# A change to a kernel

A Trainium2 kernel in Tile for eight cores. Each change is traced through the code before it is run; then its result is given, and at the end why.

## The inputs

From the reference program:

~~~python
D_MODEL = 1024
BATCH = 1
SEQ = 1024
DEPTH = 1
CTX_LEN = 256
GRID_W = 64
POOL_WIDTH = D_MODEL
POOL_GROUPS = 4
POOL_GROUP_DIM = POOL_WIDTH // POOL_GROUPS
POOL_WINDOWS = (2, 4, 8, 16)
N_HEADS = 16
QK_NOPE = 128
QK_ROPE = 64
V_DIM = 128
Q_LORA = 256
KV_LORA = 128
MLA_WIDTH = N_HEADS * V_DIM
ROPE_THETA = 10000.0
Q_BLOCK = 128
NORM_EPS = 1e-6
IN_SPLITS = (POOL_WIDTH, POOL_WIDTH, Q_LORA, KV_LORA + QK_ROPE, MLA_WIDTH, D_MODEL, D_MODEL)
IN_WIDTH = sum(IN_SPLITS)
kernel_name = "hybrid_pool_mla_prefix_dit_block"
_drawn_inputs = setup_float32
def setup_float32(seed: int = 0) -> dict:
    key = jax.random.key(0)
    ks = jax.random.split(key, 20)
    f32 = jnp.float32
    n = lambda k, shape, s: jax.random.normal(k, shape, f32) * s
    return {
        "x": n(ks[0], (BATCH, SEQ, D_MODEL), 1.0),
        "c": n(ks[1], (BATCH, D_MODEL), 1.0),
        "ctx": n(ks[2], (BATCH, CTX_LEN, D_MODEL), 1.0),
        "c_ctx": n(ks[3], (D_MODEL,), 1.0),
        "ada_w": n(ks[4], (DEPTH, D_MODEL, 3 * D_MODEL), D_MODEL ** -0.5),
        "ada_b": n(ks[5], (DEPTH, 3 * D_MODEL), 0.02),
        "norm_g": 1.0 + n(ks[6], (DEPTH, D_MODEL), 0.05),
        "w_in": n(ks[7], (DEPTH, D_MODEL, IN_WIDTH), D_MODEL ** -0.5),
        "b_gate": n(ks[8], (DEPTH, 2 * D_MODEL), 0.02),
        "w_pool": n(ks[9], (DEPTH, POOL_GROUPS, POOL_GROUP_DIM, POOL_GROUP_DIM), POOL_GROUP_DIM ** -0.5),
        "pool_scale": 1.0 + n(ks[10], (DEPTH, POOL_WIDTH), 0.1),
        "q_norm_g": 1.0 + n(ks[11], (DEPTH, Q_LORA), 0.05),
        "w_qb": n(ks[12], (DEPTH, Q_LORA, N_HEADS * (QK_NOPE + QK_ROPE)), Q_LORA ** -0.5),
        "kv_norm_g": 1.0 + n(ks[13], (DEPTH, KV_LORA), 0.05),
        "w_kvb": n(ks[14], (DEPTH, KV_LORA, N_HEADS * (QK_NOPE + V_DIM)), KV_LORA ** -0.5),
        "w_proj_pool": n(ks[15], (DEPTH, POOL_WIDTH, D_MODEL), POOL_WIDTH ** -0.5),
        "w_proj_mla": n(ks[16], (DEPTH, MLA_WIDTH, D_MODEL), MLA_WIDTH ** -0.5),
        "w_out": n(ks[17], (DEPTH, D_MODEL, D_MODEL), D_MODEL ** -0.5),
        "final_g": 1.0 + n(ks[18], (D_MODEL,), 0.05),
    }
def setup_float32(seed=0):
    import zlib
    import numpy as np
    out = dict(_drawn_inputs(seed))
    spreads = {}
    factors = {'ctx': 8.0,
     'ada_b': 4.093,
     'norm_g': 2.679,
     'b_gate': 8.0,
     'q_norm_g': 8.0,
     'kv_norm_g': 8.0}
    for name, (base, spread) in spreads.items():
        noise = np.random.default_rng([zlib.crc32(name.encode()), seed]).standard_normal(out[name].shape)
        drawn = base * np.exp(spread * noise) if base else spread * noise
        out[name] = __import__('jax').numpy.asarray(drawn.astype(out[name].dtype))
    for name, factor in factors.items():
        out[name] = (out[name] * factor).astype(out[name].dtype)
    return out
def setup_inputs():
    return {k: jnp.asarray(v).astype(jnp.bfloat16) for k, v in setup_float32(0).items()}
~~~

## The kernel

This version passes the check below.

~~~python
import contextlib
import numpy as np
from concourse import mybir
import concourse.bass as bass
from concourse.libnrt import PhysicalAddress
from concourse.masks import make_identity
from concourse.replica_groups import get_dma_mask_from_physical, logical_to_physical_core_id
F32 = mybir.dt.float32
BF = mybir.dt.bfloat16
F16 = mybir.dt.float16
AF = mybir.ActivationFunctionType
ALU = mybir.AluOpType
AX = mybir.AxisListType
GROUPS = [list(range(8))]
SYNC = (mybir.DependencyClass.Sync, mybir.DependencyReason.DATA)
def input_shard_spec():
    cores = ("core_a", "core_b", "hbm")
    return {
        "ctx": (None, cores, None),
        "ada_w": (None, None, cores),
        "ada_b": (None, cores),
    }
def _tables():
    grid_w, half = 64, 32
    t_row = np.repeat(np.arange(16, dtype=np.float32), grid_w)
    t_col = np.tile(np.arange(grid_w, dtype=np.float32), 16)
    inv = (1.0 / (10000.0 ** (np.arange(0, half, 2, dtype=np.float32) / half))).astype(np.float32)
    ar, ac = t_row[:, None] * inv, t_col[:, None] * inv
    ang = np.concatenate([ar, ar, ac, ac], axis=-1)
    cos, sin = np.cos(ang), np.sin(ang)
    sgn = np.concatenate([-np.ones(16), np.ones(16), -np.ones(16), np.ones(16)]).astype(np.float32)
    tab = np.zeros((8, 128, 1040), np.float16)
    kt = np.concatenate([cos, sin * sgn], axis=1).astype(np.float32)
    tab[:, :, 0:128] = kt.reshape(8, 128, 128)
    for r in range(8):
        c = cos[r * 128:(r + 1) * 128].T
        s = sin[r * 128:(r + 1) * 128].T
        tab[r, :, 128:256] = np.concatenate([c, c], 0)
        tab[r, :, 256:384] = np.concatenate([s, s], 0)
    rot = np.zeros((128, 128), np.float16)
    for b in range(2):
        for seg in range(2):
            o = b * 64 + seg * 32
            for j in range(16):
                rot[o + 16 + j, o + j] = -1.0
                rot[o + j, o + 16 + j] = 1.0
    tab[:, :, 384:512] = rot
    t = np.arange(1024)
    for g, w in enumerate((2, 4, 8, 16)):
        n = np.clip(t + w // 2, 0, 1024) - np.clip(t - w // 2, 0, 1024)
        tab[:, :, 512 + g * 128:640 + g * 128] = (1.0 / n).reshape(8, 1, 128)
    tab[:, :, 1024:1040] = 1.0
    tab[0, :, 1024:1032] = 0.0
    tab[7, :, 1032:1040] = 0.0
    return tab
def kernel(tc, ins, outs):
    with contextlib.ExitStack() as es:
        E = mybir.EngineType
        es.enter_context(tc.manual_schedule(engines={E.PE, E.DVE, E.Activation, E.SP, E.Pool}))
        _body(tc, ins, outs, es)
def _body(tc, ins, outs, es):
    nc = tc.nc
    out = outs[0]
    d_tab = nc.inline_tensor(_tables(), name="t_tab")
    w_in = ins["w_in"][0].rearrange("(k p) c -> p k c", p=128)
    w_qb = ins["w_qb"][0].rearrange("(k p) c -> p k c", p=128)
    sb = es.enter_context(tc.sbuf_pool(name="sb", bufs=1))
    wp = es.enter_context(tc.sbuf_pool(name="wp", bufs=6))
    at = es.enter_context(tc.sbuf_pool(name="at", bufs=2))
    a1 = es.enter_context(tc.sbuf_pool(name="a1", bufs=1))
    psr = es.enter_context(tc.psum_pool(name="psr", bufs=1))
    es0 = contextlib.ExitStack()
    ps0 = es0.enter_context(tc.psum_pool(name="ps0", bufs=5))
    def s_tile(shape, dt, name):
        return ps0.tile(shape, dt, name=name, tag="s")
    vec = sb.tile([16, 128], BF, name="vec")
    vec1 = sb.tile([11, 128], BF, name="vec1")
    vec2 = sb.tile([11, 128], BF, name="vec2")
    def rows(ap):
        return ap.rearrange("(k p) -> k p", p=128)
    nc.gpsimd.dma_start(out=vec[0:8, :], in_=rows(ins["c"][0]))
    nc.gpsimd.dma_start(out=vec[8:16, :], in_=rows(ins["c_ctx"]))
    nc.scalar.dma_start(out=vec1[0:8, :], in_=rows(ins["norm_g"][0]))
    nc.scalar.dma_start(out=vec1[8:11, :], in_=rows(ins["ada_b"][0]))
    ada = wp.tile([128, 8, 384], BF, name="ada", tag="wch")
    ada_src = ins["ada_w"][0].rearrange("(k p) c -> p k c", p=128)
    nc.sync.dma_start(out=ada[:, 0:4, :], in_=ada_src[:, 0:4, :])
    nc.scalar.dma_start(out=ada[:, 4:8, :], in_=ada_src[:, 4:8, :])
    xh = sb.tile([48, 1024], BF, name="xh")
    pid = nc.sync.partition_id()
    xo = sb.tile([128, 1024], BF, name="xo")
    nc.sync.dma_start(out=xo[:], in_=ins["x"][0, bass.ds(pid * 128, 128), :])
    nc.sync.dma_start(out=xh[0:32, :], in_=ins["ctx"][0])
    xr = ins["x"][0].rearrange("(r p) d -> r p d", p=128)
    nc.sync.dma_start(out=xh[32:40, :], in_=xr[bass.ds((pid + 7) % 8, 1), 120:128, :].rearrange("r p d -> (r p) d"))
    nc.sync.dma_start(out=xh[40:48, :], in_=xr[bass.ds((pid + 1) % 8, 1), 0:8, :].rearrange("r p d -> (r p) d"))
    wqkv = wp.tile([128, 8, 448], BF, name="wqkv", tag="wch")
    nc.sync.dma_start(out=wqkv[:, 0:4, :], in_=w_in[:, 0:4, 2048:2496])
    nc.sync.dma_start(out=wqkv[:, 4:6, :], in_=w_in[:, 4:6, 2048:2496])
    ones_b = sb.tile([128, 128], BF, name="ones_b")
    nc.vector.memset(ones_b[:], 1.0)
    def po_alloc(shape, dt, name):
        return psr.tile(shape, dt, name=name, tag="po")
    def sm_alloc(shape, dt, name):
        return psr.tile(shape, dt, name=name, tag="sm")
    def dummies(n):
        pdm = psr.tile([128, 128], F32, name="pdm", tag="f")
        for _ in range(n):
            nc.tensor.matmul(pdm[:], lhsT=ones_b[:], rhs=ones_b[:], start=True, stop=True, skip_group_check=True)
    dummies(26)
    idb = sb.tile([128, 128], BF, name="idb")
    make_identity(nc, idb[:])
    mhalf = sb.tile([128, 4], F32, name="mhalf")
    nc.gpsimd.memset(mhalf[:], -0.5)
    warm = sb.tile([128, 1], F32, name="warm")
    nc.scalar.activation(warm[:], mhalf[:, 0:1], AF.Tanh)
    idh = sb.tile([128, 128], F16, name="idh")
    nc.vector.tensor_copy(idh[:], idb[:])
    st = sb.tile([128, 8], F32, name="st")
    nc.vector.memset(st[:], 1.0)
    s3 = sb.tile([128, 4], F32, name="s3")
    nc.vector.memset(s3[:], 1.0)
    ones_h = sb.tile([128, 128], F16, name="ones_h")
    nc.vector.memset(ones_h[:], 1.0)
    nc.gpsimd.dma_start(out=vec2[0:2, :], in_=rows(ins["q_norm_g"][0]))
    nc.gpsimd.dma_start(out=vec2[2:3, :], in_=rows(ins["kv_norm_g"][0]))
    nc.gpsimd.dma_start(out=vec2[3:11, :], in_=rows(ins["pool_scale"][0]))
    qrp = sb.tile([128, 16, 128], F16, name="qrp")
    cka = sb.tile([128, 10, 129], F16, name="cka")
    nc.gpsimd.memset(qrp[:], 0.0)
    nc.gpsimd.memset(cka[:, :, 128:129], 1.0)
    def rsqrt(dst, src, eps=1e-6):
        nc.gpsimd.tensor_scalar(src, src, eps, None, ALU.add)
        nc.gpsimd.tensor_tensor(dst, src, mhalf[:, 0:1], ALU.pow)
    pv = s_tile([128, 16], BF, "pv")
    nc.tensor.transpose(pv[:], vec[:], idb[0:16, 0:16])
    vc = sb.tile([128, 16], F32, name="vc")
    nc.vector.tensor_copy(vc[:], pv[:])
    th = sb.tile([128, 16], F32, name="th")
    nc.scalar.activation(th[:], vc[:], AF.Tanh, scale=0.5)
    nc.vector.tensor_scalar(th[:], th[:], 0.5, 0.5, ALU.mult, ALU.add)
    sc = sb.tile([128, 2, 8], F16, name="sc")
    nc.vector.tensor_tensor(sc[:].rearrange("p a k -> p (a k)"), th[:], vc[:], ALU.mult)
    dummies(8)
    pv1 = s_tile([128, 11], BF, "pv1")
    nc.tensor.transpose(pv1[:], vec1[:], idb[0:11, 0:11])
    vc1 = sb.tile([128, 11], F32, name="vc1")
    nc.vector.tensor_copy(vc1[:], pv1[:])
    pa = s_tile([128, 3, 2], F32, "pa")
    for hh in range(2):
        for i in range(3):
            for k in range(hh * 4, hh * 4 + 4):
                nc.tensor.matmul(pa[:, i, :], lhsT=ada[:, k, i * 128:(i + 1) * 128], rhs=sc[:, :, k],
                                 start=(k == 0 and i == 0), stop=(k == 7), skip_group_check=True)
    dummies(20)
    adm = sb.tile([128, 3, 2], F32, name="adm")
    junk = sb.tile([128, 1024], BF, name="junk")
    junk2 = sb.tile([128, 1024], BF, name="junk2")
    nc.vector.scalar_tensor_tensor(junk2[:, 0:512], xo[:, 0:512], 1.0 / 1024, xo[:, 0:512], ALU.mult, ALU.mult, accum_out=st[:, 4:5])
    adm_i = nc.vector.tensor_tensor(adm[:], pa[:], vc1[:, 8:11].unsqueeze(2).to_broadcast([128, 3, 2]), ALU.add)
    pv2 = s_tile([128, 11], BF, "pv2")
    nc.tensor.transpose(pv2[:], vec2[:], idb[0:11, 0:11])
    vc2 = sb.tile([128, 11], F32, name="vc2")
    ps_half = sb.tile([128, 8], F32, name="ps_half")
    nc.scalar.activation(junk[:, 512:1024], xo[:, 512:1024], AF.Square, scale=1.0 / 32, accum_out=st[:, 0:1])
    adg = sb.tile([128, 8, 6], F32, name="adg")
    with tc.collective(replica_groups=GROUPS, shared_outs=[adg[:]], sems=1) as cc:
        inc = cc.remote_dma_broadcast_einops(adg[:], adm[:].rearrange("p a b -> p (a b)"),
                                             remote_sem=cc.sems[0], repeat="R p f -> S p R f")
        nc.scalar.activation(junk2[0:48, 512:1024], xh[:, 512:1024], AF.Square, scale=1.0 / 32, accum_out=st[0:48, 1:2])
        nc.vector.scalar_tensor_tensor(st[:, 0:1], st[:, 0:1], 1e-6, st[:, 4:5], ALU.add, ALU.add)
        nc.gpsimd.tensor_tensor(st[:, 2:3], st[:, 0:1], mhalf[:, 0:1], ALU.pow)
        nc.vector.scalar_tensor_tensor(junk[0:48, 0:512], xh[:, 0:512], 1.0 / 1024, xh[:, 0:512], ALU.mult, ALU.mult, accum_out=st[0:48, 5:6])
        nc.vector.scalar_tensor_tensor(st[0:48, 1:2], st[0:48, 1:2], 1e-6, st[0:48, 5:6], ALU.add, ALU.add)
        nc.gpsimd.tensor_tensor(st[:, 3:4], st[:, 1:2], mhalf[:, 0:1], ALU.pow)
        cc.wait_inc(cc.sems[0], inc, acquire=[adg[:]])
    av = adg[:].rearrange("p r (i w) -> p (r i) w", w=2)
    dgh = sb.tile([48, 48], F16, name="dgh")
    dgx = sb.tile([128, 128], F16, name="dgx")
    nc.vector.tensor_scalar(dgx[:], idh[:], st[:, 2:3], None, ALU.mult)
    AB = sb.tile([128, 2, 8, 2], F32, name="AB")
    nc.vector.scalar_tensor_tensor(AB[:, 0], av[:, 8:16, :], 1.0,
                                   vc1[:, 0:8].unsqueeze(2).to_broadcast([128, 8, 2]), ALU.add, ALU.mult)
    nc.vector.tensor_copy(AB[:, 1], av[:, 0:8, :])
    pxo = []
    for ks in ((0, 1, 2), (3, 4, 5, 6), (7,)):
        t = s_tile([128, len(ks), 128], F32, "pxo") if len(ks) > 1 else psr.tile([128, 1, 128], F32, name="pxo7", tag="sm")
        for n, k in enumerate(ks):
            nc.tensor.matmul(t[:, n, :], lhsT=xo[:, k * 128:(k + 1) * 128], rhs=dgx[:], start=True, stop=True)
            pxo.append(t[:, n, :])
    def held(dma, src):
        tc.add_manual_dep(dma.ins, src.ins.name, mybir.DependencyInfo(*SYNC), reason="exchange goes first")
    held(nc.sync.dma_start(out=wqkv[:, 6:8, :], in_=w_in[:, 6:8, 2048:2496]), adm_i)
    tab = sb.tile([128, 1040], F16, name="tab")
    tab_src = d_tab[bass.ds(pid, 1)].rearrange("r p t -> (r p) t")
    nc.sync.dma_start(out=tab[:, 0:512], in_=tab_src[:, 0:512])
    wqbt, wkvt = [], []
    for g in range(4):
        t = sb.tile([128, 2, 768], BF, name=f"wqb{g}")
        wqbt.append(t)
        t = sb.tile([128, 1024], BF, name=f"wkv{g}")
        wkvt.append(t)
    def load_g(g, after=None):
        d1 = nc.sync.dma_start(out=wqbt[g][:], in_=w_qb[:, :, g * 768:(g + 1) * 768])
        d2 = nc.sync.dma_start(out=wkvt[g][:], in_=ins["w_kvb"][0][:, g * 1024:(g + 1) * 1024])
        if after is not None:
            held(d1, after)
    W = {}
    def load_w(nm, col, k0, dst=None, between=None):
        t = dst if dst is not None else wp.tile([128, 8, 512], BF, name="wch", tag="wch")
        src = ins[nm][0].rearrange("(k p) c -> p k c", p=128)[:, k0:k0 + 8, col:col + 512]
        for hh in range(2):
            nc.sync.dma_start(out=t[:, hh * 4:(hh + 1) * 4, :], in_=src[:, hh * 4:(hh + 1) * 4, :])
            if hh == 0 and between is not None:
                between()
        W[(nm, col, k0)] = t
    load_w("w_in", 2496, 0, between=lambda: load_g(0))
    qan = sb.tile([128, 256], F16, name="qan")
    qaT = sb.tile([128, 2, 128], F16, name="qaT")
    qnT = sb.tile([128, 16, 128], F16, name="qnT", tag="A")
    qtT = sb.tile([128, 16, 128], F16, name="qtT")
    wkT = sb.tile([128, 16, 128], BF, name="wkT", tag="G")
    wqr = sb.tile([128, 2, 16, 64], BF, name="wqr", tag="B")
    qraw = sb.tile([128, 8, 128], F16, name="qraw", tag="D")
    rtmp = sb.tile([128, 8, 128], F16, name="rtmp", tag="E")
    ctmp = sb.tile([128, 8, 128], F16, name="ctmp", tag="F")
    bg = sb.tile([16, 128], BF, name="bg")
    bgT = sb.tile([128, 16], F32, name="bgT")
    nc.sync.dma_start(out=tab[:, 512:1040], in_=tab_src[:, 512:1040])
    rot_t = tab[:, 384:512]
    nc.sync.dma_start(out=bg[:], in_=ins["b_gate"].rearrange("a (k p) -> (a k) p", p=128))
    def q0(g):
        hs = slice(g * 4, g * 4 + 4)
        for k in range(2):
            nc.gpsimd.tensor_copy(wqr[:, k, hs], wqbt[g][:, k, :].rearrange("p (h c) -> p h c", c=192)[:, :, 128:192])
    def qA(g, alloc, copy):
        pw = alloc([128, 4, 128], BF, "pw")
        for j in range(4):
            nc.tensor.transpose(pw[:, j, :], wkvt[g][:, j * 256:j * 256 + 128], idb[:])
        copy(wkT[:, g * 4:g * 4 + 4, :], pw[:])
    scratch, scratch_rd = [], []
    def qB(g, alloc, copy, js=range(4)):
        pn = alloc([128, len(js), 128], F32, "pn")
        for n, j in enumerate(js):
            for k in range(2):
                m = nc.tensor.matmul(pn[:, n, :], lhsT=wqbt[g][:, k, j * 192:j * 192 + 128], rhs=qaT[:, k, :],
                                 start=(k == 0), stop=(k == 1))
                scratch.append(m.ins)
        scratch_rd.append(copy(qnT[:, g * 4 + js[0]:g * 4 + js[-1] + 1, :], pn[:]))
    def qC(g, alloc, copy, js=range(2)):
        pr = alloc([128, len(js), 128], F32, "pr")
        for n, j in enumerate(js):
            for k in range(2):
                m = nc.tensor.matmul(pr[:, n, :], lhsT=wqr[:, k, g * 4 + 2 * j:g * 4 + 2 * j + 2, :].rearrange("p a c -> p (a c)"),
                                 rhs=qaT[:, k, :], start=(k == 0), stop=(k == 1))
                scratch.append(m.ins)
        scratch_rd.append(copy(qraw[:, g * 2 + js[0]:g * 2 + js[-1] + 1, :], pr[:]))
    def qD(g, alloc, copy, js=range(4)):
        pt = alloc([128, len(js), 128], F32, "pt")
        for n, j in enumerate(js):
            h = g * 4 + j
            nc.tensor.matmul(pt[:, n, :], lhsT=wkT[:, h, :], rhs=qnT[:, h, :], start=True, stop=True)
        copy(qtT[:, g * 4 + js[0]:g * 4 + js[-1] + 1, :], pt[:])
    def qE(g, alloc, act, js=range(2), defer=None):
        n = len(js)
        gs = slice(g * 2 + js[0], g * 2 + js[-1] + 1)
        prr = alloc([128, n, 128], F32, "prr")
        nc.tensor.matmul(prr[:], lhsT=rot_t, rhs=qraw[:, gs, :], start=True, stop=True)
        cosb = tab[:, 128:256].unsqueeze(1).to_broadcast([128, n, 128])
        sinb = tab[:, 256:384].unsqueeze(1).to_broadcast([128, n, 128])
        eng = nc.gpsimd if act else nc.vector
        eng.tensor_tensor(ctmp[:, gs, :], qraw[:, gs, :], cosb, ALU.mult)
        def fin_rope():
            if act:
                nc.scalar.copy(rtmp[:, gs, :], prr[:])
                eng.tensor_tensor(rtmp[:, gs, :], rtmp[:, gs, :], sinb, ALU.mult)
            else:
                eng.tensor_tensor(rtmp[:, gs, :], prr[:], sinb, ALU.mult)
            qv = qrp[:].rearrange("p (a two) t -> p a two t", two=2)
            eng.tensor_tensor(qv[0:64, gs, 0, :], ctmp[0:64, gs, :], rtmp[0:64, gs, :], ALU.add)
            eng.tensor_tensor(qv[64:128, gs, 1, :], ctmp[64:128, gs, :], rtmp[64:128, gs, :], ALU.add)
        if defer is None:
            fin_rope()
        else:
            defer.append(fin_rope)
    kall = sb.tile([128, 8, 320], F16, name="kall")
    with tc.collective(replica_groups=GROUPS, shared_outs=[kall[:]], sems=1) as cc:
        Dgs = []
        for hf in range(2):
            Dg = a1.tile([128, 4, 128], F16, name=f"Dg{hf}")
            for j in range(4):
                nc.gpsimd.tensor_scalar(Dg[:, j, :], idh[:], av[:, 16 + hf * 4 + j, 0:1], 0.5, ALU.mult, ALU.mult)
            Dgs.append(Dg)
        hx = sb.tile([128, 8, 176], F16, name="hx")
        tmpc = sb.tile([128, 8, 48], F32, name="tmpc")
        nc.vector.tensor_scalar(dgh[:], idh[0:48, 0:48], st[0:48, 3:4], None, ALU.mult)
        pxh = s_tile([128, 8, 48], F32, "pxh")
        for k in range(8):
            nc.tensor.matmul(pxh[:, k, :], lhsT=xh[:, k * 128:(k + 1) * 128], rhs=dgh[:], start=True, stop=True)
        for k in range(3):
            nc.vector.tensor_scalar(hx[:, k, 8:136], pxo[k], AB[:, 0, k, 0:1], AB[:, 1, k, 0:1], ALU.mult, ALU.add)
            if k == 1:
                nc.vector.tensor_tensor(tmpc[:, :, 0:32], pxh[:, :, 0:32], AB[:, 0, :, 1:2].to_broadcast([128, 8, 32]), ALU.mult)
                nc.vector.tensor_tensor(hx[:, :, 144:176], tmpc[:, :, 0:32], AB[:, 1, :, 1:2].to_broadcast([128, 8, 32]), ALU.add)
        for k in range(3, 8):
            nc.scalar.activation(hx[:, k, 8:136], pxo[k], AF.Identity, bias=AB[:, 1, k, 0:1], scale=AB[:, 0, k, 0:1])
        nc.vector.tensor_copy(vc2[:], pv2[:])
        nc.vector.tensor_tensor(tmpc[:, :, 32:48], pxh[:, :, 32:48], AB[:, 0, :, 0:1].to_broadcast([128, 8, 16]), ALU.mult)
        nc.vector.tensor_scalar(ps_half[:], vc2[:, 3:11], 0.5, None, ALU.mult)
        pq = s_tile([128, 192], F32, "pq")
        pc = s_tile([32, 192], F32, "pc")
        order = (0, 3, 1, 4, 5, 6, 7, 2)
        for n, k in enumerate(order):
            if n == 5:
                for kc in range(8):
                    nc.tensor.matmul(pc[:], lhsT=hx[:, kc, 144:176], rhs=wqkv[:, kc, 256:448], start=(kc == 0), stop=(kc == 7))
            nc.tensor.matmul(pq[:], lhsT=hx[:, k, 8:136], rhs=wqkv[:, k, 256:448], start=(n == 0), stop=(n == 7))
        pqq = s_tile([128, 256], F32, "pqq")
        def pqq_mm(ks):
            for k in ks:
                nc.tensor.matmul(pqq[:], lhsT=hx[:, k, 8:136], rhs=wqkv[:, k, 0:256], start=(k == 0), stop=(k == 7))
        pqq_mm(range(8))
        g0 = psr.tile([128, 4, 128], F32, name="pg", tag="f")
        g0_todo = [(k, j) for k in range(8) for j in range(4)]
        def gate0(n):
            for k, j in g0_todo[:n]:
                nc.tensor.matmul(g0[:, j, :], lhsT=W[("w_in", 2496, 0)][:, k, j * 128:(j + 1) * 128], rhs=hx[:, k, 8:136],
                                 start=(k == 0 and j == 0), stop=(k == 7), skip_group_check=True)
            del g0_todo[:n]
        gate0(8)
        pay = sb.tile([128, 256], F16, name="pay")
        payc = sb.tile([32, 256], F16, name="payc")
        r3 = sb.tile([128, 3], F32, name="r3")
        nc.scalar.activation(junk[0:32, 0:128], pc[:, 0:128], AF.Square, scale=128 ** -0.5, accum_out=s3[0:32, 1:2])
        nc.scalar.activation(junk[:, 0:128], pq[:, 0:128], AF.Square, scale=128 ** -0.5, accum_out=s3[:, 0:1])
        nc.vector.tensor_scalar(s3[:, 1:2], s3[:, 1:2], 1e-6, None, ALU.add)
        nc.gpsimd.tensor_tensor(r3[:, 1:2], s3[:, 1:2], mhalf[:, 0:1], ALU.pow)
        nc.vector.tensor_scalar(s3[:, 0:1], s3[:, 0:1], 1e-6, None, ALU.add)
        nc.gpsimd.tensor_tensor(r3[:, 0:1], s3[:, 0:1], mhalf[:, 0:1], ALU.pow)
        nc.scalar.copy(payc[:, 0:192], pc[:])
        nc.scalar.copy(payc[:, 192:256], payc[:, 128:192])
        t1 = sb.tile([128, 64], F32, name="t1")
        t2 = sb.tile([128, 64], F32, name="t2")
        kv4 = pq[:, 128:192].rearrange("p (s h j) -> p s h j", s=2, h=2)
        sn4 = tab[:, 64:128].rearrange("p (s h j) -> p s h j", s=2, h=2)
        t24 = t2[:].rearrange("p (s h j) -> p s h j", s=2, h=2)
        nc.vector.tensor_tensor(t1[:], pq[:, 128:192], tab[:, 0:64], ALU.mult)
        nc.vector.tensor_tensor(t24[:, :, 0, :], kv4[:, :, 1, :], sn4[:, :, 0, :], ALU.mult)
        nc.vector.tensor_tensor(t24[:, :, 1, :], kv4[:, :, 0, :], sn4[:, :, 1, :], ALU.mult)
        nc.vector.tensor_tensor(pay[:, 128:192], t1[:], t2[:], ALU.add)
        nc.vector.tensor_copy(pay[:, 192:256], pay[:, 128:192])
        nc.scalar.activation(junk[:, 0:256], pqq[:], AF.Square, scale=1.0 / 16, accum_out=s3[:, 2:3])
        nc.scalar.copy(pay[:, 0:128], pq[:, 0:128])
        nc.scalar.copy(qan[:], pqq[:])
        rsqrt(r3[:, 2:3], s3[:, 2:3])
        q0(0)
        dgc = sb.tile([32, 32], F16, name="dgc")
        nc.vector.tensor_scalar(dgc[:], idh[0:32, 0:32], r3[0:32, 1:2], None, ALU.mult)
        dgk = sb.tile([128, 128], F16, name="dgk")
        nc.vector.tensor_scalar(dgk[:], idh[:], r3[:, 0:1], None, ALU.mult)
        ppr = s_tile([128, 160], F32, "ppr")
        ppt = s_tile([128, 160], F32, "ppt")
        nc.tensor.matmul(ppr[:, 0:128], lhsT=pay[:, 128:256], rhs=idh[:], start=True, stop=True)
        nc.tensor.matmul(ppr[:, 128:160], lhsT=payc[:, 128:256], rhs=idh[0:32, 0:32], start=True, stop=True)
        nc.tensor.matmul(ppt[:, 0:128], lhsT=pay[:, 0:128], rhs=dgk[:], start=True, stop=True)
        nc.tensor.matmul(ppt[:, 128:160], lhsT=payc[:, 0:128], rhs=dgc[:], start=True, stop=True)
        mine = sb.tile([128, 2, 160], F16, name="mine")
        nc.scalar.copy(mine[:, 1, :], ppr[:])
        mine_i = nc.vector.tensor_scalar(mine[:, 0, :], ppt[:], vc2[:, 2:3], None, ALU.mult)
        inc = cc.remote_dma_broadcast_einops(kall[:], mine[:].rearrange("p a t -> p (a t)"),
                                             remote_sem=cc.sems[0], repeat="R p f -> S p R f")
        load_g(1, mine_i)
        dgq = sb.tile([128, 128], F16, name="dgq")
        nc.vector.tensor_scalar(dgq[:], idh[:], r3[:, 2:3], None, ALU.mult)
        gbc = sb.tile([128, 1024], F32, name="gbc")
        for hf in range(2):
            pgb = psr.tile([128, 512], F32, name="pgb", tag=("po", "sm")[hf])
            nc.tensor.matmul(pgb[:], lhsT=ones_h[:], rhs=Dgs[hf][:].rearrange("p a b -> p (a b)"), start=True, stop=True)
            nc.scalar.copy(gbc[:, hf * 512:(hf + 1) * 512], pgb[:])
        pqa = s_tile([128, 2, 128], F32, "pqa")
        for j in range(2):
            nc.tensor.matmul(pqa[:, j, :], lhsT=qan[:, j * 128:(j + 1) * 128], rhs=dgq[:], start=True, stop=True)
        nc.vector.tensor_tensor(qaT[:], pqa[:], vc2[:, 0:2].unsqueeze(2).to_broadcast([128, 2, 128]), ALU.mult)
        qA(0, s_tile, nc.vector.tensor_copy)
        gate0(6)
        qB(0, s_tile, nc.scalar.copy, (0, 1))
        qC(0, s_tile, nc.vector.tensor_copy, (0,))
        gate0(8)
        qD(0, s_tile, nc.scalar.copy, (0, 1))
        qE(0, s_tile, False, (0,))
        qB(0, po_alloc, nc.scalar.copy, (2, 3))
        qC(0, sm_alloc, nc.vector.tensor_copy, (1,))
        gate0(6)
        cc.wait_inc(cc.sems[0], inc, acquire=[kall[:]])
    q0(1)
    mb = tab[:, 1024:1040].unsqueeze(1).to_broadcast([128, 8, 16])
    nc.gpsimd.tensor_tensor(tmpc[:, :, 32:48], tmpc[:, :, 32:48], AB[:, 1, :, 0:1].to_broadcast([128, 8, 16]), ALU.add)
    nc.gpsimd.tensor_tensor(hx[:, :, 0:8], tmpc[:, :, 32:40], mb[:, :, 0:8], ALU.mult)
    nc.gpsimd.tensor_tensor(hx[:, :, 136:144], tmpc[:, :, 40:48], mb[:, :, 8:16], ALU.mult)
    load_w("w_in", 3008, 0)
    load_g(2)
    load_w("w_in", 0, 0)
    load_g(3)
    load_w("w_in", 512, 0)
    load_w("w_in", 3520, 0)
    load_w("w_in", 1024, 0)
    wpool = sb.tile([128, 4, 2, 256], BF, name="wpool")
    nc.sync.dma_start(out=wpool[:], in_=ins["w_pool"][0].rearrange("g (k p) d -> p g k d", p=128))
    load_w("w_in", 1536, 0)
    fgb = sb.tile([128, 1024], BF, name="fgb")
    nc.sync.dma_start(out=fgb[:], in_=ins["final_g"].rearrange("(a d) -> a d", a=1).to_broadcast([128, 1024]))
    wo = [sb.tile([128, 8, 512], BF, name=f"wo{i}") for i in range(2)]
    for i in range(2):
        load_w("w_out", 512 * i, 0, dst=wo[i])
    load_w("w_in", 4032, 0)
    for i in range(4):
        load_w("w_in", 4544 + 512 * i, 0)
    for i in range(2):
        load_w("w_proj_pool", 512 * i, 0)
    for k0 in range(2):
        for i in range(2):
            load_w("w_proj_mla", 512 * i, 8 * k0)
    kcx = sb.tile([128, 2, 2, 128], F16, name="kcx")
    kal4 = kall[:].rearrange("p r (a t) -> p a r t", a=2)
    for a in range(2):
        nc.scalar.copy(kcx[:, a].rearrange("p b t -> p (b t)").rearrange("p (r t) -> p r t", t=32),
                       kal4[:, a, :, 128:160])
    def key(a, kt):
        return kall[:, kt, a * 160:a * 160 + 128] if kt < 8 else kcx[:, a, kt - 8, :]
    es0.close()
    psS = es.enter_context(tc.psum_pool(name="psS", bufs=1, reuse_waits="tile"))
    S = psS.tile([128, 2, 10, 128], F32, name="S")
    Sbank = S[:].rearrange("p a k q -> p (a k q)")
    zT = sb.tile([128, 16, 128], BF, name="zT")
    gm2 = sb.tile([128, 16, 128], BF, name="gm2")
    gp2 = sb.tile([128, 8, 128], BF, name="gp2")
    H = {}
    s0_ins, s1_ins = [], []
    def scores(h, after4=None, kts=None):
        for kt in kts or (range(10) if h % 2 == 0 else (2, 3, 4, 5, 6, 7, 8, 9, 0, 1)):
            shared = (kt >= 8) if h % 2 == 0 else (kt < 2)
            if after4 is not None and kt == (5, 7)[h % 2]:
                after4()
            for a, q in enumerate((qtT, qrp)):
                m = nc.tensor.matmul(S[:, h % 2, kt, :], lhsT=key(a, kt), rhs=q[:, h, :], start=(a == 0), stop=(a == 1), skip_group_check=True)
                if h == 0:
                    s0_ins.append(m.ins)
                else:
                    if kts:
                        s1_ins.append(m.ins)
                    for n in (("dsub1",) if shared else ("dmax", "dsub0", "dsub1")):
                        if n in H[h - 1]:
                            tc.declare_no_dep(m.ins, H[h - 1][n].ins, reason="other banks")
    def d_max(h):
        mx = at.tile([128, 128], BF, name="mx", tag="mx")
        d = nc.vector.tensor_reduce(mx[:], S[:, h % 2].rearrange("p k q -> p q k"), axis=AX.X, op=ALU.max)
        H[h] = dict(mx=mx, dmax=d)
        return d
    def p_maxT(h):
        pm = psr.tile([128, 128], BF, name="pm", tag="sm")
        nc.tensor.transpose(pm[:], H[h]["mx"][:], idb[:])
        H[h]["pm"] = pm
    def d_maxT(h):
        pm = H[h]["pm"]
        nm = at.tile([128, 1], BF, name="nm", tag="nm")
        nc.vector.reduce_max(nm[:], pm[:], axis=AX.X)
        H[h]["nm"] = nm
    def p_bcast(h):
        pb = psr.tile([128, 128], F32, name="pb", tag="sm")
        nc.tensor.matmul(pb[:], lhsT=H[h]["nm"][:].to_broadcast([128, 128]), rhs=idb[:], start=True, stop=True)
        mbc = at.tile([128, 128], F32, name="mbc", tag="mbc")
        nc.scalar.copy(mbc[:], pb[:])
        H[h]["pb"] = mbc
    def d_sub(h):
        sx = at.tile([128, 10, 128], F32, name="sx", tag="sx")
        parts = (slice(8, 10), slice(0, 8)) if h % 2 == 0 else (slice(0, 2), slice(2, 10))
        for n, b in enumerate(parts):
            nb = b.stop - b.start
            d = nc.vector.tensor_tensor(sx[:, b, :], S[:, h % 2, b, :], H[h]["pb"][:].unsqueeze(1).to_broadcast([128, nb, 128]), ALU.subtract)
            H[h][f"dsub{n}"] = d
            if h == 15:
                for m in pm_ins:
                    tc.declare_no_dep(d.ins, m.ins, reason="other banks")
            if h == 0:
                for m in s1_ins + scratch + [r.ins for r in scratch_rd]:
                    tc.declare_no_dep(d.ins, m, reason="other banks")
        H[h]["sx"] = sx
    def a_exp(h):
        P = at.tile([128, 10, 128], BF, name="P", tag="P")
        nc.scalar.activation(P[:], H[h]["sx"][:], AF.Exp, scale=192 ** -0.5)
        H[h]["P"] = P
    def p_pv(h, mid=None, at_kt=0):
        po = psr.tile([128, 129], F32, name="po", tag="po")
        for kt in range(10):
            if mid is not None and kt == at_kt:
                mid()
            nc.tensor.matmul(po[:], lhsT=H[h]["P"][:, kt, :], rhs=cka[:, kt, :], start=(kt == 0), stop=(kt == 9))
        H[h]["po"] = po
    def d_rcp(h):
        ri = at.tile([128, 1], F32, name="ri", tag="ri")
        nc.vector.reciprocal(ri[:], H[h]["po"][:, 128:129])
        H[h]["ri"] = ri
    def a_oc(h):
        ri = H[h]["ri"]
        oc = at.tile([128, 128], F16, name="oc", tag="oc")
        nc.scalar.activation(oc[:], H[h]["po"][:, 0:128], AF.Copy, scale=ri[:])
        H[h]["oc"] = oc
    def p_oT(h):
        poT = psr.tile([128, 128], F16, name="poT", tag="po")
        nc.tensor.transpose(poT[:], H[h]["oc"][:], idh[:])
        H[h]["poT"] = poT
    def a_oT(h):
        poT = H[h]["poT"]
        ocT = at.tile([128, 128], F16, name="ocT", tag="ocT")
        nc.scalar.copy(ocT[:], poT[:])
        H[h]["ocT"] = ocT
    def p_wv(h):
        pz = psr.tile([128, 128], F32, name="pz", tag="po")
        g, j = h // 4, h % 4
        nc.tensor.matmul(pz[:], lhsT=wkvt[g][:, j * 256 + 128:j * 256 + 256], rhs=H[h]["ocT"][:], start=True, stop=True)
        H[h]["pz"] = pz
    def d_z(h):
        nc.vector.scalar_tensor_tensor(zT[:, h, :], H[h]["pz"][:], 0.5, gm2[:, h, :], ALU.mult, ALU.mult)
    def f_alloc(shape, dt, name):
        return psr.tile(shape, dt, name=name, tag="f")
    def gate_evac(p, dst, a, n):
        tg = at.tile([128, 4, 128], F16, name="tg", tag="tg")
        xg = at.tile([128, 4, 128], F16, name="xg", tag="xg")
        nc.scalar.activation(tg[:, 0:n], p, AF.Tanh, scale=0.5)
        nc.scalar.copy(xg[:, 0:n], p)
        nc.gpsimd.tensor_tensor(tg[:, 0:n], tg[:, 0:n], xg[:, 0:n], ALU.mult)
        if dst is gp2:
            nc.gpsimd.tensor_tensor(tg[:, 0:n], tg[:, 0:n], xg[:, 0:n], ALU.add)
            nc.gpsimd.tensor_tensor(dst[:, a:a + n, :], tg[:, 0:n],
                                    ps_half[:, a:a + n].unsqueeze(2).to_broadcast([128, n, 128]), ALU.mult)
        else:
            nc.gpsimd.tensor_tensor(dst[:, a:a + n, :], tg[:, 0:n], xg[:, 0:n], ALU.add)
    def f_gate(dst, base, g, part=None, kouter=False, js=range(4)):
        w = W[("w_in", base, 0)]
        box = {} if part is None else {"p": part}
        def mm(j, k):
            def go():
                if not box:
                    box["p"] = f_alloc([128, 4, 128], F32, "pg")
                nc.tensor.matmul(box["p"][:, j, :], lhsT=w[:, k, j * 128:(j + 1) * 128], rhs=hx[:, k, 8:136],
                                 start=(k == 0 and (j == 0 or not kouter)), stop=(k == 7), skip_group_check=kouter)
            return go
        def evac():
            gate_evac(box["p"][:, js[0]:js[-1] + 1, :], dst, g * 4 + js[0], len(js))
        if part is not None:
            return [], evac
        if kouter:
            return [mm(j, k) for k in range(8) for j in range(4)], evac
        return [mm(j, k) for j in js for k in range(8)], evac
    uT = sb.tile([128, 8, 144], F32, name="uT")
    dT = sb.tile([128, 8, 128], F16, name="dT")
    zpT = sb.tile([128, 8, 128], BF, name="zpT")
    def pool_part(g):
        src = uT[:, 2 * g:2 * g + 2, :]
        width = 144
        for lv in range(g + 1):
            step = 1 << lv
            dst = a1.tile([128, 2, 144], F32, name=f"pl{lv % 2}", tag=f"pl{lv % 2}")
            width -= step
            nc.gpsimd.tensor_tensor(dst[:, :, 0:width], src[:, :, 0:width], src[:, :, step:step + width], ALU.add)
            src = dst
        o = 8 - (1 << g)
        m = a1.tile([128, 2, 128], F32, name="plm", tag="plm")
        cb = tab[:, 512 + g * 128:640 + g * 128].unsqueeze(1).to_broadcast([128, 2, 128])
        nc.gpsimd.tensor_tensor(m[:], src[:, :, o:o + 128], cb, ALU.mult)
        nc.gpsimd.tensor_tensor(dT[:, 2 * g:2 * g + 2, :], m[:], uT[:, 2 * g:2 * g + 2, 8:136], ALU.subtract)
    def f_u(tiles, extra=None):
        box = {}
        def alloc():
            if not box:
                t = f_alloc([128, 512], F32, "pu")
                box["p"] = t[:, 0:len(tiles) * 144].rearrange("p (n t) -> p n t", t=144)
                box["g"] = t[:, 384:512]
        def mm(n, ct, k):
            def go():
                alloc()
                w = W[("w_in", 512 * (ct // 4), 0)]
                c0 = (ct % 4) * 128
                nc.tensor.matmul(box["p"][:, n, :], lhsT=w[:, k, c0:c0 + 128], rhs=hx[:, k, 0:144],
                                 start=(k == 0), stop=(k == 7))
            return go
        def mmg(k):
            def go():
                alloc()
                dst, base, g, j = extra
                nc.tensor.matmul(box["g"], lhsT=W[("w_in", base, 0)][:, k, j * 128:(j + 1) * 128], rhs=hx[:, k, 8:136],
                                 start=(k == 0), stop=(k == 7))
            return go
        def evac():
            nc.scalar.copy(uT[:, tiles[0]:tiles[-1] + 1, :], box["p"])
            if extra is not None:
                dst, base, g, j = extra
                gate_evac(box["g"].unsqueeze(1), dst, g * 4 + j, 1)
            for g in range(4):
                if 2 * g + 1 in tiles:
                    pool_part(g)
        mms = [mm(n, ct, k) for n, ct in enumerate(tiles) for k in range(8)]
        return mms + ([mmg(k) for k in range(8)] if extra is not None else []), evac
    def f_pool(hf):
        box = {}
        def mm(j, k):
            def go():
                if not box:
                    box["p"] = psr.tile([128, 4, 128], F32, name="pp", tag="sm")
                g, e = (hf * 4 + j) // 2, j % 2
                nc.tensor.matmul(box["p"][:, j, :], lhsT=wpool[:, g, k, e * 128:(e + 1) * 128], rhs=dT[:, 2 * g + k, :],
                                 start=(k == 0), stop=(k == 1))
            return go
        def evac():
            tp = a1.tile([128, 4, 128], F32, name="tp", tag="tp")
            nc.scalar.copy(tp[:], box["p"][:])
            nc.gpsimd.tensor_tensor(zpT[:, hf * 4:hf * 4 + 4, :], tp[:], gp2[:, hf * 4:hf * 4 + 4, :], ALU.mult)
        return [mm(j, k) for j in range(4) for k in range(2)], evac
    late = {}
    def lazy(name, shape, dt, tag):
        if name not in late:
            late[name] = sb.tile(shape, dt, name=name, tag=tag)
        return late[name]
    def f_m(i):
        w = W[("w_in", 4544 + 512 * i, 0)]
        box = {}
        def mm(j, k):
            def go():
                if not box:
                    box["p"] = f_alloc([128, 4, 128], F32, "pmg")
                nc.tensor.matmul(box["p"][:, j, :], lhsT=w[:, k, j * 128:(j + 1) * 128], rhs=hx[:, k, 8:136], start=(k == 0), stop=(k == 7))
            return go
        def evac():
            thm = lazy("thm", [128, 4, 512], F16, "A")
            for j in range(4):
                nc.scalar.activation(thm[:, i, j * 128:(j + 1) * 128], box["p"][:, j, :], AF.Tanh, scale=0.5, bias=bgT[:, i * 4 + j:i * 4 + j + 1])
        return [mm(j, k) for j in range(4) for k in range(8)], evac
    def f_pp(i):
        w = W[("w_proj_pool", 512 * i, 0)]
        box = {}
        def mm(j, k):
            def go():
                if not box:
                    box["p"] = f_alloc([128, 4, 128], F32, "py")
                nc.tensor.matmul(box["p"][:, j, :], lhsT=w[:, k, j * 128:(j + 1) * 128], rhs=zpT[:, k, :], start=(k == 0), stop=(k == 7))
            return go
        def evac():
            mgp = lazy("mgp", [128, 2, 512], BF, "B")
            yp = a1.tile([128, 512], F32, name="yp", tag="tp")
            yt = a1.tile([128, 512], F32, name="yt", tag="yt")
            nc.scalar.copy(yp[:], box["p"][:].rearrange("p a t -> p (a t)"))
            nc.gpsimd.tensor_tensor(yt[:], late["thm"][:, i, :], yp[:], ALU.mult)
            nc.gpsimd.tensor_tensor(mgp[:, i, :], yt[:], yp[:], ALU.add)
        return [mm(j, k) for j in range(4) for k in range(8)], evac
    deferred = []
    def CPd(o, i):
        deferred.append(lambda: nc.scalar.copy(o, i))
    def qp(fn, g, alloc=sm_alloc):
        return [lambda: fn(g, alloc, CPd)], None
    def qe(g, alloc=sm_alloc):
        return [lambda: qE(g, alloc, True, defer=deferred)], None
    def q2(f1, f2):
        def go():
            t = sm_alloc([128, 4, 128], F32, "ec")
            f1(lambda shape, dt, name: t[:, 0:2].bitcast(BF).rearrange("p a (b t) -> p (a b) t", t=128) if dt == BF else t[:, 0:2])
            f2(lambda *a: t[:, 2:4])
        return [go], None
    CP = nc.scalar.copy
    fillers = {
        0: [f_gate(gm2, 2496, 0, g0)],
        1: [f_gate(gm2, 3008, 1, None, True), qp(qA, 1, po_alloc)],
        2: [f_u([0, 1, 2]), q2(lambda al: qE(1, al, True, defer=deferred), lambda al: qC(2, al, CPd))],
        3: [f_u([3, 4, 5]), qp(qD, 1)],
        4: [f_u([6, 7], (gm2, 3520, 2, 0)), q2(lambda al: qA(2, al, CPd), lambda al: qE(2, al, True, defer=deferred))],
        5: [f_gate(gm2, 3520, 2, js=(1, 2, 3)), qp(qB, 2)],
        6: [f_gate(gp2, 1024, 0), qp(qD, 2)],
        7: [f_gate(gp2, 1536, 1), q2(lambda al: qA(3, al, CPd), lambda al: qC(3, al, CPd))],
        8: [f_gate(gm2, 4032, 3), qp(qB, 3)],
        9: [f_m(0), qp(qD, 3)],
        10: [f_m(1), qe(3)],
        11: [f_m(2), f_pool(0)],
        12: [f_m(3), f_pool(1)],
        13: [f_pp(0)],
        14: [f_pp(1)],
    }
    def fgroup(s, i):
        fs = fillers.get(s, [])
        if i == 0:
            return fs[0] if fs else ([], None)
        return [f for x in fs[1:] for f in x[0]], [x[1] for x in fs[1:] if x[1] is not None]
    pm_ins = []
    def pm_mm(hs, js=range(8)):
        for h in hs:
            for j in js:
                w = W[("w_proj_mla", 512 * (j // 4), 8 * (h // 8))]
                m = nc.tensor.matmul(Sbank[:, j * 128:(j + 1) * 128], lhsT=w[:, h % 8, (j % 4) * 128:(j % 4 + 1) * 128],
                                     rhs=zT[:, h, :], start=(h == 0 and j % 4 == 0), stop=(h == 15), skip_group_check=True)
                pm_ins.append(m)
                for d in ("dmax", "dsub0", "dsub1"):
                    if d in H.get(15, {}):
                        tc.declare_no_dep(m.ins, H[15][d].ins, reason="other banks")
    def keys_rows(g, alloc):
        pk = alloc([128, 5, 128], F16, "pk")
        for j in range(5):
            nc.tensor.transpose(pk[:, j, :], key(0, g * 5 + j), idh[:])
        return lambda: nc.scalar.copy(cka[:, g * 5:(g + 1) * 5, 0:128], pk[:])
    def s_scratch(b):
        return lambda shape, dt, name: Sbank[:, b * 512:b * 512 + shape[1] * 128].rearrange("p (j t) -> p j t", t=128)
    scores(0)
    dm0 = d_max(0)
    qE(0, po_alloc, True, (1,))
    qD(0, sm_alloc, CP, (2, 3))
    del scratch[:], scratch_rd[:]
    qB(1, s_scratch(3), CP)
    qC(1, s_scratch(4), CP)
    rb, rc = (r.ins for r in scratch_rd)
    for m in scratch:
        tc.declare_no_dep(m, dm0.ins, reason="other banks")
    for r in (rb, rc):
        for m in s0_ins + [dm0.ins]:
            tc.declare_no_dep(r, m, reason="other banks")
    for m in scratch[8:]:
        tc.declare_no_dep(rb, m, reason="other banks")
        tc.declare_no_dep(m, rb, reason="other banks")
    for m in scratch[:8]:
        tc.declare_no_dep(rc, m, reason="other banks")
    gate0(4)
    fillers[0][0][1]()
    p_maxT(0)
    d_maxT(0)
    pk0 = keys_rows(0, po_alloc)
    scores(1, None, (2, 3, 4, 5, 6))
    p_bcast(0)
    pk0()
    scores(1, None, (7, 8, 9))
    mm1st, ev1st = fillers[1][0]
    for f in mm1st[:6]:
        f()
    pk1 = keys_rows(1, sm_alloc)
    for f in mm1st[6:8]:
        f()
    pk1()
    fillers[1][0] = (mm1st[8:], ev1st)
    d_sub(0)
    pieces = [(0, 512), (512, 768), (768, 1024)]
    py2 = [None] * 3
    def residual(n):
        c0, c1 = pieces[n]
        py2[n] = psr.tile([128, c1 - c0], F32, name="pw2", tag=("f", "sm", "po")[n])
        nc.tensor.matmul(py2[n][:], lhsT=idb[:], rhs=xo[:, c0:c1], start=True, stop=False)
    pend = None
    for s in range(1, 16):
        mm0, ev0 = fgroup(s, 0)
        mm1, ev1 = fgroup(s, 1)
        def early():
            if s >= 2:
                for f in mm1:
                    f()
                p_oT(s - 2)
                a_oT(s - 2)
        if pend is not None:
            pend()
        scores(s, early, (0, 1) if s == 1 else None)
        if s == 15:
            p_wv(s - 2)
        if s == 1:
            for f in mm1:
                f()
        for f in deferred + ev1:
            f()
        del deferred[:]
        a_exp(s - 1)
        na = len(mm0) if s == 1 or len(mm0) <= 24 else min(26, len(mm0) - 3)
        nb = min(na + 3, len(mm0))
        for f in mm0[:5]:
            f()
        if 2 <= s < 15:
            p_wv(s - 2)
        for f in mm0[5:na]:
            f()
        if s == 15:
            residual(0)
            pm_mm((0, 1))
            pm_mm((2,), range(6))
        if s == 1:
            pbg = psr.tile([128, 16], BF, name="pbg", tag="po")
            nc.tensor.transpose(pbg[:], bg[:], idb[0:16, 0:16])
        d = d_max(s)
        if s == 1:
            nc.vector.tensor_scalar(bgT[:], pbg[:], 0.5, None, ALU.mult)
        if s == 15:
            for m in pm_ins:
                tc.declare_no_dep(d.ins, m.ins, reason="other banks")
        if 2 <= s:
            d_z(s - 2)
        p_maxT(s)
        d_maxT(s)
        for f in mm0[na:nb]:
            f()
        if s == 15:
            pm_mm((2,), range(6, 8))
        p_pv(s - 1, lambda: p_bcast(s), 6 if nb > na else 8)
        d_rcp(s - 1)
        if 1 <= s:
            a_oc(s - 1)
        for f in mm0[nb:]:
            f()
        d_sub(s)
        if s == 15:
            pm_mm((3,))
            pm_mm((4,), range(4))
            p_oT(14)
            a_oT(14)
            residual(1)
        if s == 3:
            q0(3)
        if s == 1:
            q0(2)
        if s in (9, 10, 13, 15):
            n = (9, 10, 13, 15).index(s)
            i, kk = n // 2, (n % 2) * 4
            nc.gpsimd.tensor_tensor(wo[i][:, kk:kk + 4, :], wo[i][:, kk:kk + 4, :],
                                    gbc[:, i * 512:(i + 1) * 512].unsqueeze(1).to_broadcast([128, 4, 512]), ALU.mult)
        pend = ev0
    fall = [wp.tile([128, 8, 512], BF, name="fall", tag="wch") for _ in range(2)]
    a_exp(15)
    pm_mm((4,), range(4, 8))
    pm_mm((5,), range(2))
    p_wv(14)
    d_z(14)
    pm_mm((5,), range(2, 8))
    pm_mm((6, 7, 8))
    p_pv(15)
    d_rcp(15)
    a_oc(15)
    pm_mm((9, 10))
    p_oT(15)
    a_oT(15)
    pm_mm((11,))
    p_wv(15)
    d_z(15)
    pm_mm((12, 13, 14), range(4))
    residual(2)
    mgT = sb.tile([128, 8, 128], BF, name="mgT", tag="E")
    mgf = mgT[:].rearrange("p a t -> p (a t)")
    thm, mgp = late["thm"], late["mgp"]
    sf = sb.tile([128, 5], F32, name="sf")
    reads = []
    def merge(q):
        sl = slice((q % 2) * 256, (q % 2) * 256 + 256)
        tm = at.tile([128, 256], BF, name="tm", tag="tm")
        reads.append(nc.vector.scalar_tensor_tensor(tm[:], thm[:, 2 + q // 2, sl], 1.0, Sbank[:, q * 256:(q + 1) * 256], ALU.add, ALU.mult))
        nc.vector.tensor_tensor(mgf[:, q * 256:(q + 1) * 256], tm[:], mgp[:, q // 2, sl], ALU.add)
    pm_mm((15,), range(4))
    merge(0)
    merge(1)
    n = len(pm_ins)
    pm_mm((12, 13, 14, 15), range(4, 8))
    for m in pm_ins[n:]:
        for d in reads:
            tc.declare_no_dep(m.ins, d.ins, reason="other banks")
    merge(2)
    merge(3)
    def wo_mm(n, ks):
        c0, c1 = pieces[n]
        for k in ks:
            nc.tensor.matmul(py2[n][:], lhsT=mgT[:, k, :], rhs=wo[c0 // 512][:, k, c0 % 512:c0 % 512 + c1 - c0], start=False, stop=(k == 7))
    for n in range(3):
        wo_mm(n, (0, 1))
    for n in range(3):
        wo_mm(n, range(2, 8))
    cols = [(0, 256), (256, 512), (512, 768), (768, 1024)]
    yf = sb.tile([128, 1024], F32, name="yf")
    fin = sb.tile([128, 1024], BF, name="fin", tag="F")
    for n, (c0, c1) in enumerate(pieces):
        nc.scalar.activation(junk[:, c0:c1], py2[n][:], AF.Square, scale=1.0 / 32, accum_out=sf[:, n:n + 1])
        if n == 1:
            nc.vector.scalar_tensor_tensor(sf[:, 3:4], sf[:, 0:1], 1e-6, sf[:, 1:2], ALU.add, ALU.add)
        if n == 2:
            nc.vector.tensor_tensor(sf[:, 2:3], sf[:, 2:3], sf[:, 3:4], ALU.add)
        nc.vector.tensor_tensor(yf[:, c0:c1], py2[n][:], fgb[:, c0:c1], ALU.mult)
    nc.gpsimd.tensor_tensor(sf[:, 4:5], sf[:, 2:3], mhalf[:, 0:1], ALU.pow)
    dst = [fall[c0 // 512][:, :, c0 % 512:c0 % 512 + c1 - c0] for c0, c1 in cols]
    with tc.collective(replica_groups=GROUPS, shared_outs=[f[:] for f in fall], sems=4) as cc:
        for n, (c0, c1) in enumerate(cols):
            if n % 2 == 0:
                nc.vector.tensor_scalar(fin[:, c0:c1], yf[:, c0:c1], sf[:, 4:5], None, ALU.mult)
            else:
                nc.scalar.activation(fin[:, c0:c1], yf[:, c0:c1], AF.Copy, scale=sf[:, 4:5])
        for arm in tc.SwitchCoreId([mybir.EngineType.Pool], n=128):
            rank = arm.logical % 8
            first = arm.logical - rank
            phys = [logical_to_physical_core_id(first + r) for r in range(8)]
            masks = [get_dma_mask_from_physical(p, phys[0]) if p != phys[0] else 0 for p in phys]
            to = PhysicalAddress.from_phys(phys[0])
            if rank:
                for n, (c0, c1) in enumerate(cols):
                    cc.remote_dma(dst[n][:, rank, :], fin[:, c0:c1], remote_sem=cc.sems[n],
                                  pid=to.pnc, routing_id=to.rid, dma_engine_mask=masks[rank])
            else:
                cc.wait_entry_barrier(synchronizes=[f[:] for f in fall])
                for n in range(4):
                    cc.wait_inc(cc.sems[n], sum(bin(m).count("1") for m in masks), acquire=[dst[n]])
    ov = out[0].rearrange("(r p) d -> p r d", p=128)
    with tc.If(pid == 0):
        nc.sync.dma_start(out=out[0, 0:128, :], in_=fin[:])
        for n, (c0, c1) in enumerate(cols):
            nc.sync.dma_start(out=ov[:, 1:8, c0:c1], in_=dst[n][:, 1:8, :])
~~~

## The check

Each version is built for the chip and then run in the instruction-level simulator with its race detector on. The run must end, and the outputs must be finite and agree with the reference within bounds. A version can fail by a data race, a semaphore race, a deadlock, NaN or inf, wrong values, a read of memory that it has not written, or a refusal by the build. The simulator fills memory that was never written with NaN and refuses most reads of bytes that still belong to an earlier tile. Tile gives a tile its slot at its first write; tiles of one tag take their slots in the order in which the code first writes them, while other ready work may be reordered; a deadlock over slots is found when the kernel is built.

## Change 1, to the kernel above

~~~diff
--- before.py
+++ after.py
@@ -635,14 +635,15 @@
             for j in range(4):
                 nc.scalar.activation(thm[:, i, j * 128:(j + 1) * 128], box["p"][:, j, :], AF.Tanh, scale=0.5, bias=bgT[:, i * 4 + j:i * 4 + j + 1])
         return [mm(j, k) for j in range(4) for k in range(8)], evac
-    def f_pp(i):
+    def f_pp(i, kouter=False):
         w = W[("w_proj_pool", 512 * i, 0)]
         box = {}
         def mm(j, k):
             def go():
                 if not box:
                     box["p"] = f_alloc([128, 4, 128], F32, "py")
-                nc.tensor.matmul(box["p"][:, j, :], lhsT=w[:, k, j * 128:(j + 1) * 128], rhs=zpT[:, k, :], start=(k == 0), stop=(k == 7))
+                nc.tensor.matmul(box["p"][:, j, :], lhsT=w[:, k, j * 128:(j + 1) * 128], rhs=zpT[:, k, :],
+                                 start=(k == 0 and (j == 0 or not kouter)), stop=(k == 7), skip_group_check=kouter)
             return go
         def evac():
             mgp = lazy("mgp", [128, 2, 512], BF, "B")
@@ -651,7 +652,7 @@
             nc.scalar.copy(yp[:], box["p"][:].rearrange("p a t -> p (a t)"))
             nc.gpsimd.tensor_tensor(yt[:], late["thm"][:, i, :], yp[:], ALU.mult)
             nc.gpsimd.tensor_tensor(mgp[:, i, :], yt[:], yp[:], ALU.add)
-        return [mm(j, k) for j in range(4) for k in range(8)], evac
+        return [mm(j, k) for k in range(8) for j in range(4)] if kouter else [mm(j, k) for j in range(4) for k in range(8)], evac
     deferred = []
     def CPd(o, i):
         deferred.append(lambda: nc.scalar.copy(o, i))
@@ -674,13 +675,13 @@
         4: [f_u([6, 7], (gm2, 3520, 2, 0)), q2(lambda al: qA(2, al, CPd), lambda al: qE(2, al, True, defer=deferred))],
         5: [f_gate(gm2, 3520, 2, js=(1, 2, 3)), qp(qB, 2)],
         6: [f_gate(gp2, 1024, 0), qp(qD, 2)],
-        7: [f_gate(gp2, 1536, 1), q2(lambda al: qA(3, al, CPd), lambda al: qC(3, al, CPd))],
+        7: [f_gate(gp2, 1536, 1), qp(qA, 3)],
         8: [f_gate(gm2, 4032, 3), qp(qB, 3)],
         9: [f_m(0), qp(qD, 3)],
-        10: [f_m(1), qe(3)],
-        11: [f_m(2), f_pool(0)],
-        12: [f_m(3), f_pool(1)],
-        13: [f_pp(0)],
+        10: [f_m(1), qp(qC, 3)],
+        11: [f_m(2), qe(3)],
+        12: [f_m(3), f_pool(0)],
+        13: [f_pp(0, True), f_pool(1)],
         14: [f_pp(1)],
     }
     def fgroup(s, i):
@@ -816,8 +817,8 @@
             q0(3)
         if s == 1:
             q0(2)
-        if s in (9, 10, 13, 15):
-            n = (9, 10, 13, 15).index(s)
+        if s in (9, 11, 13, 15):
+            n = (9, 11, 13, 15).index(s)
             i, kk = n // 2, (n % 2) * 4
             nc.gpsimd.tensor_tensor(wo[i][:, kk:kk + 4, :], wo[i][:, kk:kk + 4, :],
                                     gbc[:, i * 512:(i + 1) * 512].unsqueeze(1).to_broadcast([128, 4, 512]), ALU.mult)
~~~

### Trace

1. Hunks in order.
 - `f_pp` gains `kouter`. This touches the `py` tile (tag "f", one 2 KiB bank), its start flags, and the group check.
 - The `return` of `f_pp` picks between two matmul orders.
 - `fillers` changes: slot 7 keeps `qA(3)` alone, in tag "sm". `qC(3)` goes to slot 10, `qE(3)` to 11, `f_pool(0)` to 12, and `f_pool(1)` to 13 beside `f_pp(0, True)`. Buffers: `wkT`, `qraw`, `ctmp`, `rtmp`, `qrp`, `zpT`, and tags "sm", "tp", "f".
 - The second multiply of `wo[0]` (kk=4) moves from s=10 to s=11.

2. The `return` line. Does `A if kouter else B, evac` return a bare list in one case? A conditional expression binds tighter than the comma, so both cases yield `(list, evac)`. `fgroup(13, 0)` therefore receives a pair.

3. Start flags in `f_pp(0, True)`. The list runs (j,k) = (0,0),(1,0),(2,0),(3,0),(0,1)... and ends at (3,7). `start=(k == 0 and (j == 0 or not kouter))` is true for (0,0) only. The tile is 4*128*4 = 2048 bytes, a whole bank. The Trainium skill's PSUM page says a starting matmul clears the written bits over the whole bank in the quadrants it writes, and a matmul without it overwrites where the bit is clear. So (1,0), (2,0) and (3,0) overwrite columns 128-511 and set their bits. From (0,1) on, each column block finds its bit set and adds.
 Could a second start in that bank spoil the sums? While `py` is open the PE also writes `pm`, `pb`, `po` and `pz`, which are other live tiles in other banks. With only (0,0) starting, no partial sum is lost. The first four matmuls stay in order, since the engine list of `manual_schedule` includes PE and matmuls complete in program order.
 With `f_pp(1)`, `kouter` is False, and the expression reduces to `start=(k == 0)` with j outermost: one group at a time, as before.

4. Who writes `zpT` before the matmuls of slot 13? Columns 0-3 come from `f_pool(0)`: its mms run in `early()` at s=12 and its evac in `for f in deferred + ev1`. Columns 4-7 come from `f_pool(1)`, now at s=13.
 At s=13 the text order is `pend()` (the `f_m(3)` evac), then `scores(13, early)` with `early` issuing the 8 pool matmuls, then ev1 with `nc.scalar.copy(tp...)` and the Pool multiply into `zpT[:, 4:8]`, then `a_exp(12)`, and only then `mm0[:5]`.
 Hence every read of `zpT` is traced after both writes, and a read-after-write edge exists. Reads of k=4..7 are indices 16-31 of mm0: index 16 lies in `mm0[5:26]`, and the rest follow in `mm0[26:29]` and `mm0[29:]`. A read of unwritten bytes is excluded by this order.

5. Can that wait close a cycle? PE at index 16 waits for Pool, Pool for the ACT copy `tp`, and ACT for the pool matmuls, which precede index 16 on PE. Ahead of `tp` on ACT are the tanhs of `f_m(3)` (PE work of s=12) and `a_oT(11)`, whose `p_oT(11)` is in the same `early`. Ahead of the multiply on Pool is the work of s=12 and before, `zpT` 0-3 included, and the `wo` multiply of s=11. The `wo` multiply of s=13 comes after it. All edges run backward in issue order, so there is no cycle.

6. Tag "sm" (one slot) at s=13: `pp` is first written in `early`, its reader `tp` is in ev1, then `pm` in `p_maxT(13)`, then `pb` inside `p_pv(12)`. The predecessor `pb` of head 12 is read by the `mbc` copy issued in s=12. Each release precedes the next first write.
 At s=10: `pr` of `qC(3)` is written in `early`, its deferred copy runs after scores, then `pm`. At s=11 `prr` has its reader in `fin_rope`, then `pm`. At s=7 `pw` follows the same path with `CPd`. `residual(1)` takes "sm" only at s=15, after `pb`.

7. Tag "f" at s=13: `py` follows `pmg` of `f_m(3)`, whose four reads are in `pend()` at the top of s=13. `f_pp(1)` allocates at s=14 after `pend()` has evacuated `py`. That closes it. Tag "tp" in a1: pool tp (s=12), pool tp (s=13), `yp` (s=14 pend), `yp` (s=15 pend). Each predecessor is read by Pool before the next ACT write is traced, so that ACT write waits on an earlier Pool instruction.

8. The query chain of group 3. `wqr` for g=3 is written by `q0(3)` at s=3, and `qaT` long before. `qC(3)` at s=10 writes `qraw[:, 6:8, :]` through the deferred copy, since `qp` passes `CPd`. The call `fn(g, alloc, CPd)` fits `qC(g, alloc, copy, js=range(2))`, so pr is [128,2,128].
 `scratch_rd.append(None)` is harmless if nobody reads it later: `[r.ins for r in scratch_rd]` is evaluated only for h == 0, in `d_sub(0)` before the loop.
 `qE(3)` at s=11 reads `qraw` one step after it is written. Its `fin_rope` fills `qrp` for heads 12-15 after `scores(11)`. First reader: `scores(12)` at s=12. `qtT` for head 12 comes from `qD(3)` at s=9, needing `wkT` (s=7) and `qnT` (`qB(3)`, s=8). All precede. Had `qE(3)` landed at s=12, `deferred` would run after `scores(12)`. It stands one step earlier.

9. Shared tags in `sb`. "B": `wqr` is now last read at s=10, and `mgp` is first written by the `f_pp(0)` evac, at the top of s=14. "A": `qnT` is last read by `qD(3)` at s=9, and `thm` first written in the pend of s=10; not moved. "E" and "F": `rtmp` and `ctmp` are last used at s=11, while `mgT` and `fin` come after the loop. No old tile is read after its successor's first write.

10. `gp2` and `dT` for the pools: `f_gate(gp2, 1536, 1)` evacuates at the top of s=8, and `dT` columns 4-7 come by s=5. Pool operands of `zpT` are `tp`, `gp2` and `zpT`, all SBUF.

11. `wo` multiply: indices 0..3 map to (wo[0],0), (wo[0],4), (wo[1],0), (wo[1],4), each half once, at 9, 11, 13, 15. The readers are `wo_mm` calls after the loop. At s=11 it queues behind `fin_rope` on Pool, so `qrp` is not held up in order.

12. The `wch` ring: the tile of `w_proj_pool` 0 is still read at s=13, and `fall` waits for it and for tile 1, read at s=14. Do any `declare_no_dep` pairs name a moved instruction? They cover scores, `dmax`/`dsub`, `pm_ins`, `reads`, and the scratch lists of group 1. None names group 3 or the pool, so no moved edge is waived.

13. Weighing. No fault was found. The riskiest new access is the read of `zpT[:, 4:8]` in the same step that writes it, closed by `for f in deferred + ev1: f()` standing ahead of `for f in mm0[:5]`. Next is the single start in the interleaved bank, closed by (0,0) being first. The forecast is a pass with values unchanged.

Verdict before the run: it passes the check (chance of passing: 95 in 100).

### Result

The version passed the check.

## Why change 1 passed

A near version deadlocked:

~~~text
concourse.bass_interp.DeadlockException: Deadlock detected!
Tile thm_1601 (needed by I-1602, InstActivation from kernel.py::636) is waiting for a slot of tag 'A' of pool 'sb' (bufs=1); all of that tag's slots are held by qnT_313.
Tile pmg_1639 (needed by I-1640, InstMatmult from kernel.py::631) is waiting for a slot of tag 'f' of pool 'psr' (bufs=1); all of that tag's slots are held by pmg_1536.
Tile wch_570 (needed by I-571, InstDMACopy from kernel.py::213) is waiting for a slot of tag 'wch' (without tag= or offset=, a tile's tag is its name) of pool 'wp' (bufs=6); all of that tag's slots are held by wch_552, wch_555, wch_558, wch_561, wch_564, wch_567.
[cut]
~~~

From that version to this one:

~~~diff
--- before.py
+++ after.py
@@ -678,7 +678,7 @@
         7: [f_gate(gp2, 1536, 1), qp(qA, 3)],
         8: [f_gate(gm2, 4032, 3), qp(qB, 3)],
-        9: [f_m(0), qp(qC, 3)],
-        10: [f_m(1), qe(3)],
-        11: [f_m(2), qp(qD, 3)],
+        9: [f_m(0), qp(qD, 3)],
+        10: [f_m(1), qp(qC, 3)],
+        11: [f_m(2), qe(3)],
         12: [f_m(3), f_pool(0)],
         13: [f_pp(0, True), f_pool(1)],
@@ -818,6 +818,6 @@
         if s == 1:
             q0(2)
-        if s in (9, 10, 13, 15):
-            n = (9, 10, 13, 15).index(s)
+        if s in (9, 11, 13, 15):
+            n = (9, 11, 13, 15).index(s)
             i, kk = n // 2, (n % 2) * 4
             nc.gpsimd.tensor_tensor(wo[i][:, kk:kk + 4, :], wo[i][:, kk:kk + 4, :],
~~~

The easiest place to break is tag `A`. `qnT` and the lazily made `thm` share one slot, so every read of `qnT` must be issued before the first tanh into `thm`. That tanh belongs to the evac of `f_m(0)`, which runs in `pend()` at the top of s=10. The protecting line is `9: [f_m(0), qp(qD, 3)]`: `early()` issues the last `qnT` reads during s=9.

The near version had `11: [f_m(2), qp(qD, 3)]`. Its message closes the circle. The `thm` activation waits for the slot held by `qnT_313`. `pmg_1639`, likely the tile of `f_m(1)` at s=10, waits for tag `f`, held by `pmg_1536`, likely that of `f_m(0)`, which the blocked tanh must read. The PE keeps its written order under `manual_schedule`, so `qD(3)` at s=11 stands behind the `f_m(1)` matmuls and `qnT` is never released. The `wch_570` wait is likely a consequence: the weight ring stops turning.

The rule is a tag's slot passing on only after the old tile's last reader. It is inferred from the check's text and the message. Moving `qC` and `qE` later is safe because `qrp` is filled at s=11, before `scores(12)`. The build stopped the near version, so nothing reaches a chip.

The trace in hindsight. The forecast was right. Step 9 decided it: "`qnT` is last read by `qD(3)` at s=9, and `thm` first written in the pend of s=10". It stated the order that holds but did not follow what a later `qD(3)` would block, and step 13 ranked the `zpT` read as riskiest instead. One detail of step 4 is off: indices 17 to 25 also lie in `mm0[5:26]`, and only 26 to 31 follow in the later slices; its conclusion is unaffected. Recounted: `mm0` has 32 entries with na=26 and nb=29, k=4..7 are indices 16 to 31, and `py` fills 2048 bytes. The pass settles in the simulator the doubts on the single start, the `zpT` wait and the "sm" and "tp" turns; it settles none of them for the chip. No step rested on left-out lines.

To carry over. When fillers are moved between steps of a manually ordered kernel, find for each one-slot tag the old tile's last reader and the new tile's first writer. Check that the reader is issued first and is not queued behind work that needs that writer.
